# A change to a kernel

A Trainium2 kernel in raw Bass. Each change is traced through the code before it is run; then its result is given, and at the end why.

## The inputs

From the reference program:

~~~python
D_MODEL = 2048
BATCH = 1
SEQ = 256
DEPTH = 2
CHUNK = 64
N_META = 16
ROPE_THETA = 500000.0
NORM_EPS = 1e-5
N_A_LAYERS = DEPTH // 2
N_B_LAYERS = DEPTH - N_A_LAYERS
A_HEADS = 8
A_HEAD_DIM = D_MODEL // (2 * A_HEADS)
A_ROT = A_HEAD_DIM // 4
A_QBLOCK = 128
B_HEAD_DIM = 64
B_Q_HEADS = D_MODEL // B_HEAD_DIM
B_KV_HEADS = 4
B_GROUP = B_Q_HEADS // B_KV_HEADS
B_ROT = B_HEAD_DIM // 4
WINDOW = 128
WINDOW_CHUNKS = WINDOW // CHUNK
DEPTH_2 = 1
Q_BLOCK = 128
SB_HEAD_DIM = 128
SB_WIDTH = D_MODEL // 4
SB_HEADS = SB_WIDTH // SB_HEAD_DIM
FOX_HEAD_DIM = 128
FOX_WIDTH = D_MODEL // 4
FOX_HEADS = FOX_WIDTH // FOX_HEAD_DIM
RWKV_HEAD_DIM = 64
RWKV_WIDTH = D_MODEL // 2
RWKV_HEADS = RWKV_WIDTH // RWKV_HEAD_DIM
DECAY_LORA = 64
AAA_LORA = 64
GATE_LORA = 160
RWKV_IN = 3 * RWKV_WIDTH + DECAY_LORA + AAA_LORA + GATE_LORA
N_BRANCHES = 3
N_IN = 3 * SB_WIDTH + 3 * FOX_WIDTH + FOX_HEADS + RWKV_IN + N_BRANCHES * D_MODEL
D_FF = 4 * D_MODEL
RMS_EPS = 1e-6
def setup_inputs(seed=0):
    out = dict(first_inputs(seed))
    for name, value in second_inputs(seed + 1).items():
        if name != "x":
            out[name + "_2"] = value
    return out
def setup_inputs(seed=0):
    import zlib
    import numpy as np
    out = dict(_drawn_inputs(seed))
    spreads = {}
    factors = {'a_lambda_k2': 3.162,
     'a_subln': 4.431,
     'kv_norm': 8.0,
     'b_norm': 8.0,
     'b_sinks': 8.0,
     'rwkv_k_k_2': 51.884,
     'rwkv_ln_w_2': 2.737,
     'rwkv_ln_b_2': 25.241}
    for name, (base, spread) in spreads.items():
        noise = np.random.default_rng([zlib.crc32(name.encode()), seed]).standard_normal(out[name].shape)
        drawn = base * np.exp(spread * noise) if base else spread * noise
        out[name] = jnp.asarray(drawn.astype(out[name].dtype))
    for name, factor in factors.items():
        out[name] = (out[name] * factor).astype(out[name].dtype)
    return out
~~~

## The kernel

This version passes the check below. Parts that the changes do not touch are left out, as marked.

~~~python
from contextlib import ExitStack
import concourse.bass as bass
import numpy as np
from concourse import mybir
ALU = mybir.AluOpType
ACT = mybir.ActivationFunctionType
F32 = mybir.dt.float32
F32R = mybir.dt.float32r
AX = mybir.AxisListType
D = 2048
SEQ = 256
META = 16
NT = SEQ + META
KT = D // 128
CHUNK = 64
# ... lines 16 to 36 left out
    at, n = {}, 0
    for name, size in sizes:
        at[name] = (n, n + size)
# ... lines 40 to 45 left out
LEVELS = (1, 2, 4, 8, 16, 32)
# ... lines 47 to 53 left out
        self.sem, self.per = sem, len(names)
# ... lines 55 to 57 left out
    def step(self, name):
        self.now += 1
        if self.at_[name] != self.now:
            raise ValueError(f"step {name} out of order, at {self.now}")
        self.now %= self.per
        return 1
    def at(self, name, i=0):
        return self.at_[name] + self.per * i
# ... lines 66 to 77 left out
def build(nc, w, x, params, consts, lora, rows, out, spill):
    with ExitStack() as ctx:
# ... lines 80 to 103 left out
        ps = ctx.enter_context(nc.psum_tensor("ps", [128, 8, 512], F32))
        def c(name, rows=128):
            a, b = C_AT[name]
            return C[0:rows, a:b]
# ... lines 108 to 142 left out
        def tile(pe, phase_name, t, i, per, parts, n, m=128, ready=None, late=()):
# ... lines 144 to 269 left out
        def mm(o, lhsT, rhs, start=True, stop=True):
            return nc.tensor.matmul(o, lhsT, rhs, start=start, stop=stop)
# ... lines 272 to 649 left out
        def start_dve(dve):
# ... lines 651 to 671 left out
            for s in range(4):
                h = slice(8 * (s % 2), 8 * (s % 2) + 8)
                dve.wait_ge(hi_done, s // 2 + 1)
                nc.vector.tensor_tensor(wl[:, s // 2, h, :], raw[:, s, :, :], wh[:, s // 2, h, :].bitcast(F32),
                                        ALU.subtract)\
# ... lines 677 to 713 left out
        def attn_a_sum(pe, i):
            T, V = SA["t"], SA["v"]
            pe.wait_ge(V.sem, V.at("sqs", i))
            mm(ps[:, 2, 0:NT], c("ones"), fa["sqo"][:, 0, :])\
                .then_inc(T.sem, T.step("osum"))
        def attn_a_pe(pe):
# ... lines 720 to 724 left out
            for i in range(HEADS_A):
# ... lines 726 to 763 left out
                for d in range(2):
                    o = ps[:, 6 + d, :]
                    f = slice(128 * d, 128 * d + 128)
                    for n, (v_, w_) in enumerate(((0, 0), (0, 1), (1, 0))):
                        mm(o[:, 0:NT], vs[v_][0:META, 2, f], wms[w_][0:META, :], start=(n == 0), stop=False)
                    for at, tok in ((256, 0), (0, 1)):
                        for v_, w_ in ((0, 0), (0, 1), (1, 0)):
                            ins = mm(o[:, 0:256], vs[v_][:, tok, f], wts[w_][:, at:at + 256], start=False,
# ... lines 772 to 777 left out
        def attn_a_scores(pe, i, lower, upper):
# ... lines 779 to 796 left out
            for tok in range(2):
                for d in range(2):
                    nc.tensor.transpose(ps[:, 2, 256 * tok + 128 * d:256 * tok + 128 * d + 128],
                                        fa["vT"][:, d, 128 * tok:128 * tok + 128], c("ident"))
            for d in range(2):
                ins = nc.tensor.transpose(ps[0:META, 3, 128 * d:128 * d + 128], fa["vT"][:, d, 256:NT], c("ident"))
            ins\
                .then_inc(T.sem, T.step("vt"))
        def attn_a_act(act):
            A, T, V = SA["a"], SA["t"], SA["v"]
            for i in range(HEADS_A):
# ... lines 808 to 824 left out
                for d in range(2):
# ... lines 826 to 828 left out
                    nc.scalar.activation(fa["vT"][:, d, :], ps[:, d, 0:NT], ACT.Copy)\
# ... lines 830 to 877 left out
        def attn_a_dve(dve):
# ... lines 879 to 918 left out
            for i in range(HEADS_A):
# ... lines 920 to 934 left out
                for tok, rows in enumerate((128, 128, META)):
                    src = ps[0:rows, 2 + tok // 2, 256 * (tok % 2):256 * (tok % 2) + 256]
                    dve.wait_ge(A.sem, A.at("vh2" if tok == 2 else "vh1", i))
                    nc.vector.scalar_tensor_tensor(
                        out=vs[1][0:rows, tok, :], in0=src, scalar=st[0:rows, A_COL + tok:A_COL + tok + 1],
                        in1=vs[0][0:rows, tok, :].bitcast(F32), op0=ALU.mult, op1=ALU.subtract)\
# ... lines 941 to 964 left out
                nc.vector.tensor_tensor(wms[1][0:META, :], ps[0:META, 3, 0:NT], wms[0][0:META, :].bitcast(F32), ALU.subtract)\
                    .then_inc(V.sem, V.step("wTml"))
                dve.wait_ge(A.sem, A.at("wT", i))
                nc.vector.tensor_tensor(wts[1][:, 128:512], ps[:, 2, 0:384], wts[0][:, 128:512].bitcast(F32), ALU.subtract)\
# ... lines 969 to 1004 left out
        YB = phase("gain_b", a="y0 y1 y2 y3")["a"]
# ... lines 1006 to 1101 left out
        def turn_kv(pe):
            pe.wait_ge(SK["v"].sem, SK["v"].at("v3"))
            kv = f2["kv"]
            for b in range(5):
                keys = slice(64 * b - 64, 64 * b) if b else slice(NT - 64, NT)
                for k in range(2):
                    for a in range(2):
                        at = 256 * (b % 2) + 128 * k
                        ins = mm(ps[64 * a:64 * a + 64, 4 + b // 2, at:at + 128], kv[:, 2 + k, keys], c("ident"))
            ins\
                .then_inc(SK["t"].sem, SK["t"].step("vt"))
        def attn_b_pe(pe):
# ... lines 1114 to 1116 left out
            def quad(o, lhsT, rhs, start=True, stop=True):
                return nc.tensor.matmul(o, lhsT, rhs, start=start, stop=stop, skip_group_check=True)
# ... lines 1119 to 1122 left out
            for s in range(STEPS_B):
# ... lines 1124 to 1127 left out
                halves = [(slice(64 * a, 64 * a + 64), 2 + a) for a in range(2)]
                for rows, at, keys, to in ((slice(0, 64), 0, slice(0, 80), 48), (slice(64, 128), 64, slice(0, 144), 48),
# ... lines 1130 to 1132 left out
                    for r_, b in halves:
                        ins = quad(ps[rows, b, to + keys.start:to + keys.stop], q[r_, s % 2, at:at + 64],
# ... lines 1135 to 1170 left out
                for b, cols, w_ in ((0, slice(0, 256), w2[:, 256:512]), (1, slice(0, 256), wx[:, 0:256]),
                                    (2, slice(0, 256), wx[:, 256:512]), (3, slice(128, 256), w2[:, 0:128]),
                                    (4, slice(128, 256), w2[:, 128:256])):
                    for a in range(2):
                        r_ = slice(64 * a, 64 * a + 64)
                        ins = quad(o[r_, cols], v2[r_, b, 64 * g:64 * g + 64], w_[r_, :], start=(b == 0),
# ... lines 1177 to 1217 left out
        def attn_b_dve(dve):
# ... lines 1219 to 1240 left out
            flat = ps[:, 4:7, :].rearrange("p a b -> p (a b)")
            nc.vector.tensor_copy(f2["v2"].rearrange("p a b -> p (a b)"), flat[:, 0:1280])\
# ... lines 1243 to 1292 left out
        two = TwoNorms("two", ("fin", "mix_pre"), SEQ, b_out.blocks(),
                       carve([("pairs", 2 * PAIR), ("sq", 2, 2 * SEQ), ("sum", 2 * SEQ), ("gain", KT), ("col", 4), ("rs", SEQ)]))
        NCH = SEQ // CHUNK
# ... lines 1296 to 1298 left out
        SS = phase("rw_small", a="tanh sig0 sig1", v=" ".join(f"d{k} n{k} m{k}" for k in range(3)))
        fr = carve([("pair_y", KT * SEQ), ("gc", 6, 256), ("aq", 8, 128), ("bx", 8, 64), ("cx", 8, 64), ("LT", 8, 64),
                    ("BQ", 8, 64), ("CA", 8, 64), ("CQ", 8, 64), ("X", 8, 64), ("Y", 8, 64), ("bT", 8, 64),
                    ("cT", 8, 64), ("vT", 8, 64), ("gab", 4, 256), ("tab", 4, 256), ("a", 2, 256), ("ec", 2, 256),
                    ("enc", 2, 256), ("t1", 2, 256), ("g", 2, 256), ("bon", 2, 256), ("S", 128), ("R", 128), ("U", 128),
# ... lines 1304 to 1308 left out
        gab, tab, om = fr["gab"], fr["tab"], fr["om"]
        tmp = {n: og[:, 2 * k:2 * k + 2, 0:256] for k, n in enumerate("r k v kk".split())}
        tmp.update({n: fr[n] for n in "a ec enc t1 g bon".split()})
        zs = C[:, C_AT["cos_a"][0]:C_AT["cos_a"][0] + 1024].rearrange("p (a b) -> p a b", a=4)
        H4 = range(4)
        ST = phase("attn_z",
                   a="va abs exp ln relu zm0 zm1 zm2 ew ya fabs fexp fln frelu " + " ".join(f"x{k}" for k in range(8)) + " vb yb",
                   t="z logw ya f wt yb",
                   v="sq_a l m0 m1 fb ya fl ncum fm0 fm1 fm2 sq_b mx0 mx1 nb rr " + " ".join(f"n{k}" for k in range(8)) + " wt yb")
# ... lines 1318 to 1326 left out
        def zz_pe(pe):
            A, T, V = ST["a"], ST["t"], ST["v"]
            L, W, pr, vv = fz["p"], fz["q"], fz["p"], fz["vv"]
            def value_tile(t, between=None):
                k = VALUES.index(t) % 4
                if t == 8:
                    pe.wait_ge(two.V.sem, two.V.at(f"x{KT - 1}"))
                if t == 23:
                    pe.wait_ge(V.sem, V.at("ya"))
                token_tile(pe, FIRST["zz"] + t, 0, k, (ps[:, 4, :], ps[:, 5, :]), hh, hl, between=between)\
                    .then_inc(tile_done, 1)
            def dense(ts):
                for t in ts:
# ... lines 1340 to 1348 left out
                    elif t >= 2:
                        pe.wait_ge(two.V.sem, two.V.at(f"z{t - 2}"))
                    acc = ps[:, 6 + t % 2, :]
                    if t == 3:
                        opening(pe, "zz", acc, hh, hl, SEQ, Quarters(two.V, "l_"), t).then_inc(tile_done, 1)
                    elif t < 3:
                        for k in range(6):
                            if t == 0 and k in (0, 3):
                                pe.wait_ge(two.V.sem, two.V.at("l11" if k == 0 else "l15"))
                            if t == 0 and k == 4:
                                two.pe_sum(pe)
                            if t == 1 and k == 1:
                                two.pe_all(pe)
# ... lines 1362 to 1367 left out
            def weigh(k, step):
                for h in H4:
                    o = ps[:, 4 + h // 2, 256 * (h % 2):256 * (h % 2) + 256]
                    mm(o, vv[:, 4 * k + h, 0:128], W[:, h, 0:256], stop=False)
                    ins = mm(o[:, 128:256], vv[:, 4 * k + h, 128:256], W[:, h, 256:384], start=False)
# ... lines 1373 to 1376 left out
            for h in H4:
                mm(ps[:, h, 0:256], zk_a[:, h, 0:128], zq_a[:, h, :])
# ... lines 1379 to 1384 left out
            for h in H4:
# ... lines 1386 to 1388 left out
                on_mask(o[:, 128:256], c("ones"), L[:, h, 256:384])
# ... lines 1390 to 1395 left out
            weigh(0, "ya")
# ... lines 1397 to 1422 left out
            weigh(1, "yb")
            dense(range(30, 33))
        def zz_act(act):
# ... lines 1426 to 1429 left out
            def land(ts):
                for t in ts:
# ... lines 1432 to 1443 left out
                    else:
# ... lines 1445 to 1447 left out
                        nc.scalar.activation(tmp["rkv"[q]][:, p_, :], acc, ACT.Copy, scale=om[:, p_, q:q + 1])\
                            .then_inc(SZ.sem, SZ.step(f"z{t}"))
            two.act_root(act)
            act.dma_start(fr["lw"], lora[:, 0:2, :]).then_inc(lora_in, 16)
            land(range(0, 1))
            two.act_pair(act, 0)
            two.act_pair(act, 1)
            land(range(1, 2))
            two.act_pair(act, 2)
            two.act_pair(act, 3)
            land(range(2, 9))
            act.wait_ge(two.V.sem, two.V.at(f"x{KT - 1}"))
# ... lines 1460 to 1478 left out
            mask = c("not_after").unsqueeze(1).to_broadcast([128, 4, 128])
            for k in range(3):
                nc.scalar.activation(ps[:, 0:4, 128 * k:128 * k + 128], mask, ACT.Copy, scale=0.0 if k == 1 else 1.0)\
# ... lines 1482 to 1488 left out
            act.wait_ge(T.sem, T.at("ya"))
            nc.scalar.activation(yh[:, 0:4, :], ybank, ACT.Copy)\
                .then_inc(A.sem, A.step("ya"))
# ... lines 1492 to 1504 left out
            S = SS["a"]
            act.wait_ge(SS["v"].sem, SS["v"].at("m0"))
            nc.scalar.activation(zs[0:64, 0, :], zs[0:64, 0, :], ACT.Tanh)\
                .then_inc(S.sem, S.step("tanh"))
            act.wait_ge(SS["v"].sem, SS["v"].at("m2"))
            nc.scalar.activation(zs[:, 1, :], zs[:, 1, :], ACT.Sigmoid)\
                .then_inc(S.sem, S.step("sig0"))
            nc.scalar.activation(zs[32:64, 2, :], zs[32:64, 2, :], ACT.Sigmoid)\
                .then_inc(S.sem, S.step("sig1"))
# ... lines 1514 to 1526 left out
            act.wait_ge(T.sem, T.at("yb"))
            nc.scalar.activation(yh[:, 4:8, :], ybank, ACT.Copy)\
                .then_inc(A.sem, A.step("yb"))
            land(range(30, 33))
        def zz_dve(dve):
            A, T, V, Q = ST["a"], ST["t"], ST["v"], SS["v"]
            flat = "p a b -> p (a b)"
# ... lines 1534 to 1536 left out
            dve.wait_ge(two.V.sem, two.V.at("z2"))
# ... lines 1538 to 1540 left out
            nc.vector.scalar_tensor_tensor(out=L.rearrange(flat), in0=fz["q"].rearrange(flat), scalar=-1.0,
                                                  in1=u.rearrange(flat), op0=ALU.mult, op1=ALU.subtract)\
# ... lines 1543 to 1552 left out
            for k, (name, j, rows, t) in enumerate((("mu_wa", 0, slice(0, 128), 12), ("mu_g", 0, slice(0, 128), 14),
# ... lines 1554 to 1558 left out
                nc.vector.tensor_tensor(old[rows, 1:256], x_[:, 0:255], x_[:, 1:256], ALU.subtract)\
# ... lines 1560 to 1569 left out
            dve.wait_ge(A.sem, A.at("ya"))
            nc.vector.tensor_tensor(yl[:, 0:4, :], ybank, yh[:, 0:4, :].bitcast(F32), ALU.subtract)\
                .then_inc(V.sem, V.step("ya"))
# ... lines 1573 to 1576 left out
            nc.vector.tensor_tensor_scan(f[0:4, 0, :], c("ones", 4)[:, 0:1].to_broadcast([4, 256]),
                                                f[0:4, 1, :], 0.0, ALU.mult, ALU.add)\
                .then_inc(V.sem, V.step("ncum"))
            mask = c("future").unsqueeze(1).to_broadcast([128, 4, 128])
            dve.wait_ge(A.sem, A.at("ew"))
            for k in range(2):
                nc.vector.tensor_copy(ps[:, 0:4, 256 * k:256 * k + 128], mask)\
# ... lines 1584 to 1610 left out
            def landed(t):
                p_, q = (t - 27) // 3, (t - 27) % 3
                o = tmp["rkv"[q]][:, p_, 1:256]
# ... lines 1614 to 1618 left out
                landed(t)
            dve.wait_ge(A.sem, A.at("yb"))
            nc.vector.tensor_tensor(yl[:, 4:8, :], ybank, yh[:, 4:8, :].bitcast(F32), ALU.subtract)\
                .then_inc(V.sem, V.step("yb"))
            for t in (30, 31, 32):
                landed(t)
        lv = LEVELS[1:]
        ROUNDS = RW_TILES // 2
        NB = 2 * NCH
        SH = phase("rw_head", v="kk0 kk1", a="sqk nrm", t="kk")
        SLR = phase("low_rank", t="lora")["t"]
        SW = phase("rwkv",
                   a="w0 w1 a0 a1 g ea ec enc end vT bT cT " + " ".join(f"t1_{b}" for b in lv)
# ... lines 1632 to 1639 stand in the diff
        SF = phase("fill", a="f0 f1 f2 f3 f4 g4 f5 f6 f7 f8 f9 f10 f11 f12 f13 f14 f15 g15")["a"]
        SL = phase("land", v="l5 l6 l7 l8 l9 l10")["v"]
        SHB = phase("first_half", t="b4 b15")["t"]
        SKN = phase("key_norm", v="max rec kkn")["v"]
        SMA = phase("merge_a", v="prod sum")["v"]
        SMB = phase("merge_b", v="prod sum")["v"]
        SY = phase("split_yc", a="h0 h1", v="l0 l1")
        Xv = {"M": (fr["M"], fr["cx"])}
        LAND = {5: ("r", 0), 6: ("k", 0), 7: ("v", 0), 8: ("r", 1), 9: ("k", 1), 10: ("v", 1)}
        def col(pair, k):
            at = P_AT["rw"][0] + 10 * pair + k
            return P[:, at:at + 1]
        def in_pairs(x):
            return x.rearrange("p (a n) t -> p a (n t)", a=2)
        def halves():
            return (slice(0, 64), slice(64, 128))
# ... lines 1656 to 1671 left out
        def fill(pe, i, parts):
            for part in parts:
# ... lines 1674 to 1679 left out
                if t in (4, 15):
                    if k == 0:
                        pe.wait_ge(ST["v"].sem, ST["v"].at("yb"))
# ... lines 1683 to 1705 left out
                if k < 4:
                    for kt in range(4 * k, 4 * k + 4):
                        mm(acc, wh[:, slot, kt, :], hh[:, kt, 0:SEQ], start=(kt == 0), stop=False)
                        mm(acc, wh[:, slot, kt, :], hl[:, kt, 0:SEQ], start=False, stop=False)
                else:
                    pe.wait_ge(lo_done, 2 * q + k - 3)
                    for kt in range(8 * (k - 4), 8 * (k - 4) + 8):
                        ins = mm(acc, wl[:, slot, kt, :], hh[:, kt, 0:SEQ], start=False, stop=(kt == 15))
# ... lines 1714 to 1729 left out
        def gate_out(act, i, t):
# ... lines 1731 to 1742 left out
            else:
                z_, p_ = LAND[t]
                if t == 5:
                    act.wait_ge(SW["v"].sem, SW["v"].at("rkk", i))
                if t == 7:
                    act.wait_ge(SW["v"].sem, SW["v"].at("bonus", i))
                    act.wait_ge(SW["t"].sem, SW["t"].at("tr", i))
                nc.scalar.activation(tmp[z_][:, p_, :], acc, ACT.Copy,
# ... lines 1751 to 1762 left out
        def land(dve, i, t):
# ... lines 1764 to 1766 left out
            o = tmp[z_][:, p_, 1:256]
# ... lines 1768 to 1781 left out
        def rwkv_pe(pe):
            A, T, V, HA, HT, HV = SW["a"], SW["t"], SW["v"], SH["a"], SH["t"], SH["v"]
            aq, bx, cx, S, lw = fr["aq"], fr["bx"], fr["cx"], fr["S"], fr["lw"]
            X, Y, T1 = fr["X"], fr["Y"], tmp["enc"].rearrange("p a (n t) -> p (a n) t", t=CHUNK)
            id64 = c("id64")
            def quad(o, lhsT, rhs, start=True, stop=True):
                return nc.tensor.matmul(o, lhsT, rhs, start=start, stop=stop, skip_group_check=True)
            cells = [(b, p_, NCH * p_ + b, halves()[r], halves()[r ^ p_])
                     for b in range(NCH) for p_ in range(2) for r in range(2)]
            def norm_kk(i):
                pe.wait_ge(HA.sem, HA.at("sqk", i))
                mm(ps[:, 3, :], c("hones"), fr["CA"].rearrange("p a b -> p (a b)"))\
                    .then_inc(HT.sem, HT.step("kk"))
            def low_rank(i):
                pe.wait_ge(lora_in, 16 * i + 16)
                for p_ in range(2):
                    f = slice(256 * p_, 256 * p_ + 256)
                    mm(ps[:, 0, f], lw[0:64, p_, 0:128], zs[0:64, 0, :])
                    mm(ps[:, 1, f], lw[64:128, p_, 0:128], zs[64:128, 0, :])
                for p_ in range(2):
                    f = slice(256 * p_, 256 * p_ + 256)
                    mm(ps[:, 2, f], lw[:, p_, 128:256], zs[:, 1, :], stop=False)
                    ins = mm(ps[:, 2, f], lw[32:64, p_, 256:384], zs[32:64, 2, :], start=False)
# ... lines 1805 to 1808 left out
            for i in range(ROUNDS):
                if i == 0:
                    fill(pe, i, range(0, 10))
                    norm_kk(0)
                    fill(pe, i, range(10, 36))
                else:
                    fill(pe, i, range(0, 36))
                pe.wait_ge(V.sem, V.at("c", i))
                for b, p_, k, r_, h_ in cells:
                    quad(ps[h_, p_, 128 * b:128 * b + 128], bx[r_, k, :], aq[r_, k, :])
                for b, p_, k, r_, h_ in cells:
                    quad(ps[h_, 2 + p_, 128 * b:128 * b + 128], cx[r_, k, :], aq[r_, k, :])
                pe.wait_ge(V.sem, V.at("rkk", i))
                for b, p_, k, r_, h_ in cells:
                    ins = quad(ps[h_, 4 + p_, 64 * b:64 * b + 64], aq[r_, k, 0:64], bx[r_, k, :])
# ... lines 1824 to 1842 stand in the diff
                for step, l in enumerate(lv):
                    pe.wait_ge(V.sem, V.at(f"M{l}", i))
                    if step:
                        pe.wait_ge(V.sem, V.at(f"X{lv[step - 1]}", i))
                    M = Xv["M"][step % 2]
                    for b, p_, k, r_, h_ in cells:
                        ins = quad(ps[r_, 4 + p_, 64 * b:64 * b + 64], M[h_, k, :], X[h_, k, :])
                    ins\
# ... lines 1851 to 1864 stand in the diff
                pe.wait_ge(V.sem, V.at(f"Y{lv[-1]}", i))
                pe.wait_ge(A.sem, A.at("vT", i))
                chunk = [[(64 * p_, p_, k, r_, h_) for b, p_, k, r_, h_ in cells[4 * n:4 * n + 4]] for n in range(NCH)]
                def ahead_r(n):
                    for at, p_, k, r_, h_ in chunk[n]:
                        ins = quad(ps[r_, 4 + p_, 0:64], fr["CA"][h_, k, :], fr["vT"][h_, k, :], stop=(n == 0))
                    return ins
                def ahead_y(n):
                    for at, p_, k, r_, h_ in chunk[n]:
                        quad(ps[r_, p_, 64 * n:64 * n + 64], fr["vT"][h_, k, :], fr["CQ"][h_, k, :], start=(n == 0),
                             stop=False)
                ahead_r(0)\
                    .then_inc(T.sem, T.step("R0"))
                ahead_y(0)
                for n in range(NCH):
                    two, y_ = chunk[n], slice(64 * n, 64 * n + 64)
                    if n:
                        pe.wait_ge(V.sem, V.at(f"P{n - 1}", i))
                        for at, p_, k, r_, h_ in two:
                            ins = quad(ps[r_, 4 + p_, 0:64], aq[r_, k, 0:64], S[r_, at:at + 64], start=False)
                        ins\
                            .then_inc(T.sem, T.step(f"R{n}"))
                        for at, p_, k, r_, h_ in two:
                            quad(ps[r_, p_, y_], S[r_, at:at + 64], aq[r_, k, 64:128], start=False, stop=False)
                    fill(pe, i, range(68 + 4 * n, 70 + 4 * n))
                    pe.wait_ge(V.sem, V.at(f"R{n}", i))
                    for at, p_, k, r_, h_ in two:
                        ins = quad(ps[h_, 4 + p_, 64:128], Y[r_, k, :], fr["R"][r_, at:at + 64])
                    ins\
                        .then_inc(T.sem, T.step(f"U{n}"))
# ... lines 1895 to 1906 stand in the diff
                        .then_inc(T.sem, T.step(f"y{n}"))
                    fill(pe, i, range(70 + 4 * n, 72 + 4 * n))
                pe.wait_ge(V.sem, V.at("ys", i))
                mm(ps[:, 5, :], c("hones"), tmp["t1"].rearrange("p a b -> p (a b)"))\
                    .then_inc(T.sem, T.step("mean"))
                fill(pe, i, range(84, 86))
                if i < ROUNDS - 1:
                    norm_kk(i + 1)
                    low_rank(i + 1)
                fill(pe, i, range(86, 88))
                pe.wait_ge(A.sem, A.at("sqy", i))
                mm(ps[:, 4, :], c("hones"), tmp["t1"].rearrange("p a b -> p (a b)"))\
                    .then_inc(T.sem, T.step("var"))
                fill(pe, i, range(88, 96))
        def rwkv_act(act):
            A, T, V, HA, HT, HV = SW["a"], SW["t"], SW["v"], SH["a"], SH["t"], SH["v"]
            flat = "p a b -> p (a b)"
            def decays(i):
                act.wait_ge(V.sem, V.at("cb", i))
                nc.scalar.activation(ps[:, 0, :], tmp["t1"].rearrange(flat), ACT.Exp, scale=-DECAY)\
                    .then_inc(A.sem, A.step("ea"))
                nc.scalar.activation(ps[:, 5, :], tmp["ec"].rearrange(flat), ACT.Exp, scale=-DECAY)\
                    .then_inc(A.sem, A.step("ec"))
                act.wait_ge(A.sem, A.at("g", i))
                nc.scalar.activation(ps[:, 2, :], tmp["ec"].rearrange(flat), ACT.Exp, scale=DECAY)\
                    .then_inc(A.sem, A.step("enc"))
                ends = tmp["ec"][:, :, CHUNK - 1:SEQ:CHUNK]
                act.wait_ge(A.sem, A.at("enc", i))
                nc.scalar.activation(ends, ends, ACT.Exp, scale=-DECAY)\
                    .then_inc(A.sem, A.step("end"))
            def head(i):
                act.wait_ge(HV.sem, HV.at("kk1", i))
                nc.scalar.activation(fr["CA"].rearrange("p (a n) t -> p a (n t)", a=2), tmp["kk"], ACT.Square)\
# ... lines 1940 to 1943 left out
            for i in range(ROUNDS):
# ... lines 1945 to 1955 left out
                if i < ROUNDS - 1:
                    act.dma_start(fr["lw"], lora[:, 2 * i + 2:2 * i + 4, :]).then_inc(lora_in, 16)
# ... lines 1958 to 1961 left out
                nc.scalar.activation(tmp["g"].rearrange(flat), ps[:, 2, :], ACT.Copy)\
# ... lines 1963 to 1971 left out
                nc.scalar.activation(in_pairs(fr["vT"]), ps[:, 2:4, 0:256], ACT.Copy)\
                    .then_inc(A.sem, A.step("vT"))
                nc.scalar.activation(in_pairs(fr["bT"]), ps[:, 0:2, 0:256], ACT.Copy, scale=-1.0)\
                    .then_inc(A.sem, A.step("bT"))
                nc.scalar.activation(in_pairs(fr["cT"]), ps[:, 0:2, 256:512], ACT.Copy)\
                    .then_inc(A.sem, A.step("cT"))
                take(act, i, 7)
                for k, l in enumerate(lv):
                    act.wait_ge(T.sem, T.at(f"T{l}", i))
                    nc.scalar.activation(tmp["enc"], ps[:, 4:6, 0:256], ACT.Copy)\
# ... lines 1982 to 1988 left out
                for n in range(NCH):
                    act.wait_ge(T.sem, T.at(f"U{n}", i))
                    nc.scalar.activation(fr["U"].rearrange("p (a b) -> p a b", a=2), ps[:, 4:6, 64:128], ACT.Copy)\
# ... lines 1992 to 2001 left out
                nc.scalar.activation(tmp["t1"], tmp["enc"], ACT.Square)\
# ... lines 2003 to 2013 left out
        def rwkv_dve(dve):
            A, T, V, HA, HT, HV = SW["a"], SW["t"], SW["v"], SH["a"], SH["t"], SH["v"]
            aq, bx, cx, S = fr["aq"], fr["bx"], fr["cx"], fr["S"]
            flat = "p a b -> p (a b)"
            r, k, v, kk, ec, enc, t1 = (tmp[n] for n in "r k v kk ec enc t1".split())
            g, bon = tmp["g"], tmp["bon"]
            def mask(name):
                return c(name).unsqueeze(1).to_broadcast([128, NB, 64])
            def mask4(name):
                return c(name).unsqueeze(1).unsqueeze(1).to_broadcast([128, 2, NCH, 64])
            def blocks(x):
                return x.rearrange("p a (n t) -> p a n t", t=CHUNK)
# ... lines 2026 to 2046 left out
            for i in range(ROUNDS):
                dve.wait_ge(A.sem, A.at("w1", i))
                nc.vector.tensor_tensor_scan(ec.rearrange(flat), c("reset"), ps[:, 0, :], 0.0, ALU.mult, ALU.add)\
                    .then_inc(V.sem, V.step("cum"))
                dve.wait_ge(V.sem, V.at("cum", i))
                if i:
                    dve.wait_ge(V.sem, V.at("gy", i - 1))
                nc.vector.tensor_tensor(t1.rearrange(flat), ec.rearrange(flat), ps[:, 0, :], ALU.subtract)\
                    .then_inc(V.sem, V.step("cb"))
# ... lines 2056 to 2064 left out
                dve.wait_ge(V.sem, V.at("am1", i))
                nc.vector.scalar_tensor_tensor(out=k, in0=pair(4), scalar=1.0, in1=k, op0=ALU.add, op1=ALU.mult)\
                    .then_inc(V.sem, V.step("k2"))
                dve.wait_ge(A.sem, A.at("ea", i))
                dve.wait_ge(SKN.sem, SKN.at("kkn", i))
                nc.vector.tensor_tensor(of(aq[:, :, 0:64]), blocks(kk), blocks(pair(0)), ALU.mult)\
                    .then_inc(V.sem, V.step("a"))
                dve.wait_ge(A.sem, A.at("ec", i))
                nc.vector.tensor_tensor(of(aq[:, :, 64:128]), blocks(r), blocks(pair(5)), ALU.mult)\
                    .then_inc(V.sem, V.step("q"))
                dve.wait_ge(V.sem, V.at("a", i))
                nc.vector.tensor_tensor(kk, kk, pair(1), ALU.mult)\
                    .then_inc(V.sem, V.step("ka"))
                dve.wait_ge(A.sem, A.at("enc", i))
                dve.wait_ge(V.sem, V.at("ka", i))
                nc.vector.tensor_tensor(of(bx), blocks(kk), blocks(pair(2)), ALU.mult)\
# ... lines 2081 to 2088 left out
                dve.wait_ge(V.sem, V.at("rk1", i))
                nc.vector.tensor_tensor(enc, pair(5), k, ALU.mult)\
                    .then_inc(V.sem, V.step("rkk"))
                merge(dve, i, SMA, 0, "g4")
                dve.wait_ge(T.sem, T.at("grams", i))
                lt = ps[:, 0:2, :].rearrange("p a (n t) -> p (a n) t", t=128)
                cc = ps[:, 2:4, :].rearrange("p a (n t) -> p (a n) t", t=128)
                nc.vector.tensor_tensor(fr["LT"], lt[:, :, 0:64], mask("strict"), ALU.mult)\
                    .then_inc(V.sem, V.step("LT"))
                nc.vector.scalar_tensor_tensor(out=fr["BQ"], in0=lt[:, :, 64:128], scalar=-1.0, in1=mask("incl"),
                                               op0=ALU.mult, op1=ALU.mult)\
                    .then_inc(V.sem, V.step("BQ"))
                nc.vector.tensor_tensor(fr["CA"], cc[:, :, 0:64], mask("strict"), ALU.mult)\
# ... lines 2102 to 2120 stand in the diff
                    .then_inc(V.sem, V.step("x0"))
                dve.wait_ge(V.sem, V.at("x0", i))
                nc.vector.tensor_tensor(of(fr["X"]), mask4("id64"), first_x, ALU.subtract)\
                    .then_inc(V.sem, V.step("x1"))
# ... lines 2125 to 2132 stand in the diff
                for step, l in enumerate(lv):
                    dve.wait_ge(T.sem, T.at(f"dY{l}", i))
                    if l != lv[-1]:
# ... lines 2136 to 2144 stand in the diff
                    if step != 1:
                        land(dve, i, {0: 7, 2: 8, 3: 9, 4: 10}[step])
                for n in range(NCH):
                    dve.wait_ge(T.sem, T.at(f"R{n}", i))
                    nc.vector.tensor_copy(fr["R"].rearrange("p (a b) -> p a b", a=2), ps[:, 4:6, 0:64])\
                        .then_inc(V.sem, V.step(f"R{n}"))
                    if n == NCH - 1:
                        break
                    dve.wait_ge(T.sem, T.at(f"y{n}", i))
                    end = ec[:, :, CHUNK * (n + 1) - 1:CHUNK * (n + 1)].to_broadcast([128, 2, 64])
                    S3 = S.rearrange("p (a b) -> p a b", a=2)
                    if n == 0:
                        nc.vector.tensor_tensor(S3, ps[:, 2:4, 0:64], end, ALU.mult)\
                            .then_inc(V.sem, V.step("P0"))
                    else:
                        nc.vector.tensor_tensor(ps[:, 2:4, 0:64], S3, ps[:, 2:4, 0:64], ALU.add)\
                            .then_inc(V.sem, V.step(f"S{n}"))
                        dve.wait_ge(V.sem, V.at(f"S{n}", i))
# ... lines 2163 to 2171 left out
                nc.vector.scalar_tensor_tensor(out=enc, in0=pair(5), scalar=-1.0 / 64, in1=t1,
# ... lines 2173 to 2180 left out
                nc.vector.tensor_tensor(pair(5), enc, pair(4), ALU.mult)\
# ... lines 2182 to 2188 left out
                nc.vector.tensor_tensor(pair(5), pair(5), bon, ALU.add)\
# ... lines 2190 to 2194 left out
            nc.vector.tensor_tensor(yl[:, 0:6, :], og[:, 8:14, 0:256], yh[:, 0:6, :].bitcast(F32), ALU.subtract)\
                .then_inc(SY["v"].sem, SY["v"].step("l0"))
            dve.wait_ge(SY["a"].sem, SY["a"].at("h1"))
            nc.vector.tensor_tensor(yl[:, 6:8, :], og[:, 14:16, 0:256], yh[:, 6:8, :].bitcast(F32), ALU.subtract)\
# ... lines 2199 to 2256 left out
        def bc_dve(dve):
            dve.wait_ge(SGC.sem, SGC.at("g9"))
            dve.wait_ge(SMB.sem, SMB.at("sum", ROUNDS - 1))
            def rest(t):
                f = slice(2 * t, 2 * t + 2)
                dve.wait_ge(split_m.A.sem, split_m.A.at(f"h{t}"))
                nc.vector.tensor_tensor(hl[:, f, 0:SEQ], xT[:, f, 0:SEQ], hh[:, f, 0:SEQ].bitcast(F32), ALU.subtract)\
# ... lines 2264 to 2291 left out
        row = fx["mg"][:, 8:16, :].rearrange("p a b -> p (a b)")
# ... lines 2293 to 2295 left out
        sums = ps[:, 6, 0:4].rearrange("p (a b) -> p a b", b=2)[:, :, 0]
# ... lines 2297 to 2306 left out
        def column_sums(pe, src, steps):
            for b in range(2):
                ins = mm(ps[:, 6, 2 * b:2 * b + 2], src[:, 128 * b:128 * b + 128], c("ones")[:, 0:2])
            ins.then_inc(steps.sem, steps.step("sum"))
        def spread_column(pe, col, steps):
            for b in range(2):
                ins = mm(factor[:, 128 * b:128 * b + 128], col[:, b:b + 1].to_broadcast([128, 128]), c("ident"))
# ... lines 2314 to 2398 left out
                    act.wait_ge(V.sem, V.at("both"))
# ... lines 2400 to 2423 left out
        def mix_dve(dve):
            A, T, V = SX["a"], SX["t"], SX["v"]
            a, b = (P_AT[g][0] for g in ("mix_post", "mlp_pre"))
            nc.vector.tensor_tensor(fx["both"], P[:, a:a + KT], P[:, b:b + KT], ALU.mult)\
                .then_inc(V.sem, V.step("both"))
# ... lines 2429 to 2455 left out
            def rest(k):
                f, n, u_ = piece(k)
                dve.wait_ge(A.sem, A.at(f"n{k}"))
                nc.vector.tensor_tensor(hl[:, f, 0:SEQ], u_, hh[:, f, 0:SEQ].bitcast(F32), ALU.subtract)\
# ... lines 2460 to 2551 left out
        def mlp_dve(dve):
# ... lines 2553 to 2603 left out
            def body(i):
                for t in range(16):
# ... lines 2606 to 2612 left out
                    nc.vector.tensor_tensor(gl[:, t, :], sq, gh[:, t, :].bitcast(F32), ALU.subtract)\
# ... lines 2614 to 2686 left out
        def _(act):
# ... lines 2688 to 2692 left out
            b_out.act(act, two)
# ... lines 2694 to 2699 left out
        def _(dve):
# ... lines 2701 to 2711 left out
            two.dve_gain(dve)
            b_out.dve_early(dve, two)
            two.dve_col(dve)
            two.dve_pair(dve)
# ... lines 2716 to 2735 left out
        def _(pool):
            def rest(i, s):
# ... lines 2738 to 2740 left out
                nc.gpsimd.tensor_tensor(wl[:, s // 2, h, :], raw[:, s, :, :],
                                        wh[:, s // 2, h, :].bitcast(F32), ALU.subtract)\
# ... lines 2743 to 2745 left out
            for low_, high_ in ((1, FIRST["b"] // 2), (FIRST["b"] // 2, third_), (third_ + 1, N_TILES // 2)):
# ... lines 2747 to 2751 left out
                if high_ == third_:
# ... lines 2753 to 2755 left out
                    for s in range(2):
                        h = slice(8 * s, 8 * s + 8)
                        nc.gpsimd.tensor_tensor(third_l[:, h, :], raw[:, 2 + s, :, :], third_h[:, h, :].bitcast(F32),
                                                ALU.subtract)\
# ... lines 2760 to 2762 left out
def constants():
    q = np.arange(128)
    same = (q[:, None] // 64) == (q[None, :] // 64)
    col, row = q[None, :], q[:, None]
    t = {
        "ident": np.eye(128), "ones": np.ones((128, 128)), "hones": same, "tri": row >= col,
        "after": col > row, "not_after": np.where(col <= row, NEG, 0), "future": np.where(col > row, NEG, 0),
    }
    own, half = row % 64, col[:, 0:64]
    t["id64"], t["strict"], t["incl"] = own == half, own < half, own <= half
    for b in LEVELS:
        t[f"lev{b}"] = (own // (2 * b) == half // (2 * b)) & ((own // b) % 2 == 0) & ((half // b) % 2 == 1)
    t["lev1t"] = (own // 2 == half // 2) & (own % 2 == 1) & (half % 2 == 0)
    t["reset"] = np.broadcast_to(np.arange(512) % 64 != 0, (128, 512))
    pos = np.concatenate([np.arange(SEQ) + META, np.arange(META)]).astype(np.float32)
    for name, dim in (("a", 32), ("b", 16)):
        inv = np.float32(ROPE_THETA) ** (-np.arange(0, dim, 2, dtype=np.float32) / np.float32(dim))
        ang = (pos[None, :] * inv[:, None]).astype(np.float32)
        cos, sin = np.ones((128, NT)), np.zeros((128, NT))
# ... lines 2782 to 2795 left out
def lay_out(w):
    tiles = np.zeros((128, N_TILES, TILE), np.float32)
# ... lines 2798 to 2886 left out
    for k, key in enumerate(("q1", "k1", "q2", "k2")):
# ... lines 2888 to 2907 left out
    tiles, lora, p = lay_out(w)
# ... lines 2909 to 2918 left out
~~~

## The check

Each version is built for the chip and then run in the instruction-level simulator with its race detector on. The run must end, and the outputs must be finite and agree with the reference within bounds. A version can fail by a data race, a semaphore race, a deadlock, NaN or inf, wrong values, a read of memory that it has not written, or a refusal by the build. The simulator fills memory that was never written with NaN and refuses most reads of bytes that still belong to an earlier tile.

## Change 1, to the kernel above

~~~diff
--- before.py
+++ after.py
@@ -1632,8 +1632,8 @@
                      + " " + " ".join(f"U{n}" for n in range(NCH)) + " sqy root",
                    t="grams bon tr " + " ".join(f"T{b} dY{b}" for b in lv)
                      + " " + " ".join(f"R{n} U{n} y{n}" for n in range(NCH)) + " mean var",
-                   v="cum cb am0 am1 k2 a q ka b c rk0 rk1 rkk LT BQ CA CQ ya0 ya1 bonus x0 x1 M2 yb0 yb1 "
-                     "M4 X2 Y2 M8 X4 Y4 M16 X8 Y8 M32 X16 Y16 Y32 "
+                   v="cum cb am0 am1 k2 a q ka b c rk0 rk1 rkk LT BQ CA CQ ya0 ya1 yb0 yb1 yb2 bonus0 bonus1 bonus x0 x1 M2 "
+                     "M4 X2 y2 z2 Y2 M8 X4 y4 z4 Y4 M16 X8 y8 z8 Y8 M32 X16 y16 z16 Y16 y32 z32 Y32 "
                      + " ".join(f"R{n} S{n} P{n}" if 0 < n < NCH - 1 else (f"R{n} P{n}" if n == 0 else f"R{n}")
                                 for n in range(NCH))
                      + " ys yc grec gn gl0 gl1 gb gy")
@@ -1824,19 +1824,19 @@
                 ins\
                     .then_inc(T.sem, T.step("grams"))
                 for p_ in range(2):
-                    ins = mm(ps[:, 4 + p_, 256:512], c("hones"), tmp["enc"][:, p_, :])
+                    for r in range(2):
+                        r_, h_ = halves()[r], halves()[r ^ p_]
+                        ins = quad(ps[h_, 4 + p_, 256:512], c("ones")[r_, 0:64], tmp["enc"][r_, p_, :])
                 ins\
                     .then_inc(T.sem, T.step("bon"))
                 fill(pe, i, range(36, 42))
-                pe.wait_ge(V.sem, V.at("ya1", i))
+                pe.wait_ge(V.sem, V.at("yb2", i))
                 for at, src in ((0, bx), (256, cx)):
                     for b, p_, k, r_, h_ in cells:
                         quad(ps[h_, p_, at + 64 * b:at + 64 * b + 64], src[r_, k, :], id64[r_, :])
                 for b, p_, k, r_, h_ in cells:
-                    quad(ps[h_, 2 + p_, 64 * b:64 * b + 64], tmp["v"][r_, p_, CHUNK * b:CHUNK * b + CHUNK], id64[r_, :])
-                for b, p_, k, r_, h_ in cells:
-                    if p_:
-                        ins = quad(ps[r_, 2, 256 + 64 * b:320 + 64 * b], bx[r_, k, :], aq[r_, k, 0:64])
+                    ins = quad(ps[h_, 2 + p_, 64 * b:64 * b + 64], tmp["v"][r_, p_, CHUNK * b:CHUNK * b + CHUNK],
+                               id64[r_, :])
                 ins\
                     .then_inc(T.sem, T.step("tr"))
                 fill(pe, i, range(42, 48))
@@ -1851,14 +1851,14 @@
                         .then_inc(T.sem, T.step(f"T{l}"))
                     fill(pe, i, range(48 + 4 * step, 50 + 4 * step))
                     pe.wait_ge(A.sem, A.at(f"t1_{l}", i))
-                    pe.wait_ge(V.sem, V.at(f"Y{lv[step - 1]}" if step else "yb1", i))
+                    pe.wait_ge(V.sem, V.at(f"Y{lv[step - 1]}" if step else "yb2", i))
                     for b in range(NCH):
                         own = cells[4 * b:4 * b + 4]
                         for b, p_, k, r_, h_ in own:
                             if l != lv[-1]:
                                 quad(ps[h_, 4 + p_, 256 + 64 * b:320 + 64 * b], Y[r_, k, :], T1[r_, k, :])
                         for b, p_, k, r_, h_ in own:
-                            ins = quad(ps[r_, 3, 64 * k:64 * k + 64], T1[r_, k, :], Y[r_, k, :])
+                            ins = quad(ps[h_, 3 - p_, 64 * b:64 * b + 64], T1[r_, k, :], Y[r_, k, :])
                     ins\
                         .then_inc(T.sem, T.step(f"dY{l}"))
                     fill(pe, i, range(50 + 4 * step, 52 + 4 * step))
@@ -1895,12 +1895,12 @@
                     if n < NCH - 1:
                         for at, p_, k, r_, h_ in two:
                             quad(ps[r_, 2 + p_, 0:64], fr["cT"][h_, k, :], fr["vT"][h_, k, :], stop=False)
+                        ahead_y(n + 1)
                     pe.wait_ge(A.sem, A.at(f"U{n}", i))
                     if n < NCH - 1:
                         for at, p_, k, r_, h_ in two:
                             quad(ps[r_, 2 + p_, 0:64], fr["bT"][h_, k, :], fr["U"][h_, at:at + 64], start=False)
                         ahead_r(n + 1)
-                        ahead_y(n + 1)
                     for at, p_, k, r_, h_ in two:
                         ins = quad(ps[r_, p_, y_], fr["U"][h_, at:at + 64], fr["BQ"][h_, k, :], start=False)
                     ins\
@@ -2102,19 +2102,26 @@
                     .then_inc(V.sem, V.step("CA"))
                 nc.vector.tensor_tensor(fr["CQ"], cc[:, :, 64:128], mask("incl"), ALU.mult)\
                     .then_inc(V.sem, V.step("CQ"))
-                first_y = (lt[:, 0:4, 0:64], ps[:, 2, 256:512].rearrange("p (n t) -> p n t", t=CHUNK))
-                def begin_y(p_, name):
+                first_y = (lt[:, 0:4, 0:64], lt[:, 4:8, 0:64])
+                across = tuple(zip(halves(), reversed(halves())))
+                def mask_y(p_, name):
                     nc.vector.tensor_tensor(first_y[p_], first_y[p_], mask("lev1")[:, 0:4, :], ALU.mult)\
-                        .then_inc(V.sem, V.step(f"{name}0"))
-                    dve.wait_ge(V.sem, V.at(f"{name}0", i))
-                    nc.vector.tensor_tensor(fr["Y"][:, 4 * p_:4 * p_ + 4, :], mask("id64")[:, 0:4, :], first_y[p_],
-                                            ALU.subtract)\
-                        .then_inc(V.sem, V.step(f"{name}1"))
+                        .then_inc(V.sem, V.step(name))
+                    dve.wait_ge(V.sem, V.at(name, i))
                 dve.wait_ge(V.sem, V.at("LT", i))
-                begin_y(0, "ya")
+                mask_y(0, "ya0")
+                nc.vector.tensor_tensor(fr["Y"][:, 0:4, :], mask("id64")[:, 0:4, :], first_y[0], ALU.subtract)\
+                    .then_inc(V.sem, V.step("ya1"))
+                mask_y(1, "yb0")
+                for (r_, h_), name in zip(across, ("yb1", "yb2")):
+                    nc.vector.tensor_tensor(fr["Y"][r_, 4:8, :], mask("id64")[r_, 0:4, :], first_y[1][h_], ALU.subtract)\
+                        .then_inc(V.sem, V.step(name))
                 dve.wait_ge(T.sem, T.at("bon", i))
-                nc.vector.tensor_tensor(bon, ps[:, 4:6, 256:512], v, ALU.mult)\
-                    .then_inc(V.sem, V.step("bonus"))
+                nc.vector.tensor_tensor(bon[:, 0, :], ps[:, 4, 256:512], v[:, 0, :], ALU.mult)\
+                    .then_inc(V.sem, V.step("bonus0"))
+                for (r_, h_), name in zip(across, ("bonus1", "bonus")):
+                    nc.vector.tensor_tensor(bon[r_, 1, :], ps[h_, 5, 256:512], v[r_, 1, :], ALU.mult)\
+                        .then_inc(V.sem, V.step(name))
                 land(dve, i, 5)
                 first_x = ps[:, 4:6, 0:256].rearrange("p a (n t) -> p a n t", t=CHUNK)
                 nc.vector.tensor_tensor(first_x, first_x, mask4("lev1t"), ALU.mult)\
@@ -2125,8 +2132,6 @@
                 nc.vector.tensor_tensor(fr["M"], fr["LT"], mask(f"lev{lv[0]}"), ALU.mult)\
                     .then_inc(V.sem, V.step(f"M{lv[0]}"))
                 dve.wait_ge(T.sem, T.at("tr", i))
-                dve.wait_ge(A.sem, A.at("vT", i))
-                begin_y(1, "yb")
                 nc.vector.tensor_tensor(cx, fr["LT"], mask(f"lev{lv[1]}"), ALU.mult)\
                     .then_inc(V.sem, V.step(f"M{lv[1]}"))
                 land(dve, i, 6)
@@ -2136,9 +2141,13 @@
                         nc.vector.tensor_tensor(in_pairs(fr["X"]), in_pairs(fr["X"]), ps[:, 4:6, 256:512],
                                                 ALU.subtract)\
                             .then_inc(V.sem, V.step(f"X{l}"))
-                    nc.vector.tensor_tensor(fr["Y"].rearrange(flat), fr["Y"].rearrange(flat), ps[:, 3, :],
-                                            ALU.subtract)\
-                        .then_inc(V.sem, V.step(f"Y{l}"))
+                    own = fr["Y"][:, 0:4, :].rearrange(flat)
+                    nc.vector.tensor_tensor(own, own, ps[:, 3, 0:256], ALU.subtract)\
+                        .then_inc(V.sem, V.step(f"y{l}"))
+                    for (r_, h_), name in zip(across, "zY"):
+                        other = fr["Y"][r_, 4:8, :].rearrange(flat)
+                        nc.vector.tensor_tensor(other, other, ps[h_, 2, 0:256], ALU.subtract)\
+                            .then_inc(V.sem, V.step(f"{name}{l}"))
                     if step + 2 < len(lv):
                         nc.vector.tensor_tensor(Xv["M"][step % 2], fr["LT"], mask(f"lev{lv[step + 2]}"), ALU.mult)\
                             .then_inc(V.sem, V.step(f"M{lv[step + 2]}"))
~~~

### Trace

**Step 1. The hunks.**
1. The `v` list of `SW` gains yb2, bonus0, bonus1, y{l}, z{l}; yb moves ahead of bonus.
2. PE: `bon` becomes four 64×64 `quad`s into `ps[h_, 4+p_, 256:512]`; `tr` waits `yb2` instead of `ya1`; the extra gram into `ps[r_, 2, 256:512]` goes; `tr` increments on the last v transpose.
3. PE level loop: waits `yb2` instead of `yb1`; dY moves from `ps[r_, 3, 64k]` to `ps[h_, 3-p_, 64b]`, banks 3 and 2.
4. PE chunk loop: `ahead_y(n+1)` moves above the wait on `A U{n}`.
5. DVE: `first_y[1]` becomes `lt[:, 4:8, 0:64]` (bank 1); Y and `bon` of pair 1 are read across halves.
6. DVE: `wait_ge(A vT)` and `begin_y(1, "yb")` are removed.
7. DVE: the Y update is split into three instructions on banks 3 and 2.

**Step 2. Does `step()` raise at build?** DVE emits ya0, ya1, yb0, yb1, yb2, bonus0, bonus1, bonus, x0, x1, M2, M4. With `lv` = 2, 4, 8, 16, 32: step 0 gives X2, y2, z2, Y2 (`zip(across, "zY")`), M8; step 2 gives X8 y8 z8 Y8 M32; step 3 has no M; step 4 gives y32 z32 Y32. The list matches name for name, and the T list is unchanged.

**Step 3. Values of `first_y[1]`.** Bank 1 holds `quad(ps[h_, p_, 128b], bx[r_], aq[r_])` with `h_ = halves()[r ^ 1]`. The removed matmul computed `bx[r_]`, `aq[r_, k, 0:64]` into `ps[r_]`: the same product on the other half. `across` is (lo, hi), (hi, lo), so `Y[r_]` takes `first_y[1][h_]`. `lev1` uses `own = row % 64`, equal on both halves. The values agree. `mask_y(1)` rewrites columns 0:64 of each block in bank 1 after `dve.wait_ge(V LT)`; `BQ` reads columns 64:128, other bytes. `yb1` and `yb2` follow the wait inside `mask_y`. PE overwrites banks 0:2 only after `yb2`, which counts all of these.

**Step 4. Legality of the crossed operands.** In `yb1` the SBUF input `mask("id64")[r_]` starts at partition 0, the PSUM input at 64, the output at 0. The Trainium skill, "VectorE: DVE Perf Modes", says the compiler back end compares start partitions of the SBUF inputs only, and the hang it warns of needs two SBUF tensor inputs in different quadrants. Each new instruction (yb, bonus, z, Y) has one SBUF and one PSUM tensor input, with fp32 throughout. Neither condition is met.

**Step 5. `bon`.** `hones` is a block of ones per half; `c("ones")[r_, 0:64]` against `enc[r_, p_]` gives that half's sum on 64 output partitions, N = 256. The tiles are (0,0)→bank 4 lo, (64,64)→bank 4 hi, (0,64)→bank 5 hi, (64,0)→bank 5 lo. Two row tiles share a bank but in disjoint quadrants; each is a single group with start and stop. `bon[r_,1]` reads `ps[h_, 5]`, where the sum of `r_` lies. `pe.wait_ge(V rkk)` still precedes them, `T bon` is on the last one, and the DVE waits for it.

**Step 6. dY into bank 3 (p_ = 0).** At step 0 this writes `ps[:, 3, 0:256]`, as the old code did for k = 0..3. ACT reads `ps[:, 2:4, 0:256]` for `vT`, then issues bT, cT, then `t1_2` on the same counter. PE waits `A t1_{l}`, a higher count than `vT`, so both banks have been read by ACT. That wait covers what hunk 6 drops: the `vT` wait only protected the DVE's access to bank 2 beside ACT, and the DVE now first returns to bank 2 after `T dY2`, which lies behind `t1_2`. `dve.wait_ge(T tr)` stays for the `cx` overwrite.

**Step 7. dY into bank 2 (p_ = 1).** `3 - 1 = 2`, columns 64b = 0, 64, 128, 192. `z{l}` reads `ps[hi, 2, 0:256]` into `Y[lo, 4:8]`, matching k = 4+b; the product for `r_` = lo sits on `h_` = hi. Step 1 (l = 4): PE waits `Y2`, the last of y2, z2, Y2, before rewriting banks 2 and 3. Step 4 (l = 32) waits `Y16`, and the chunk loop waits `Y32` before `cT` writes `ps[r_, 2+p_, 0:64]`. The first step's `yb2` wait is already met. Write-after-write on `Y`: `yb1`/`yb2` precede z2 through `T dY2`. Does another user hold bank 2 in this window? `fill`'s `acc` and the bank of `take`/`merge` are in lines left out. In the printed lines the next bank-2 writers are `low_rank(i+1)` and `decays`, after `ys`.

**Step 8. `tr` increment.** It now sits on the last v transpose. The Trainium skill, "TensorE: Matmul & The Clock Gate", states that matmuls start and end in program order, so it covers the bx, cx and v reads. Banks 2:4 were read by CA and CQ before `yb2`. `gate_out` at t = 7 waits `bonus` and `tr`; `bonus` is the last of the three readers of `v`.

**Step 9. `ahead_y(n+1)` moved up.** Operands `vT` and `CQ` are covered by `A vT` and `Y32`. It writes `ps[r_, p_, 64(n+1):...]` in banks 0 and 1 with `start=False`. Does ACT still read those banks for bT and cT? Those counts lie below `t1_2`, waited for long before. Bits: `ahead_y(0)` with start clears banks 0 and 1 on each written quadrant; n = 0 moves columns 64:128, n = 2 columns 192:256, each first written with clear bits, so overwritten, then added to by the `S` and `U` matmuls in unchanged order. No start matmul on banks 0 or 1 falls between; `cT` starts are in banks 2 and 3. In the chunk loop ACT's `U` copies read banks 4:6 and the DVE reads 4:6 or 2:4. The reader of banks 0:2 (`ys`) is in lines left out and comes after the loop's P steps in the list. Has the `cT` group a new neighbour problem? `ahead_y` only separates it from its `bT` continuation, in other banks.

**Step 10. Deadlock.** PE waits `yb2` after `fill(36, 42)`. Past `rkk` the DVE reaches `yb2` needing only `T grams`, the `g4` of its `merge` and its own counts, none of them behind `T bon`. No wait was added on a later PE or ACT step, so the change adds no cycle.

**Step 11. Weighing.** The step list builds, each crossed read picks the half that PE wrote, and every removed wait is covered. The riskiest new access is the dY write into `ps[h_, 2, 0:256]`, closed by `pe.wait_ge(A.sem, A.at(f"t1_{l}", i))` against ACT and by the wait on `Y{lv[step-1]}` against the DVE. The forecast is a pass.

Verdict before the run: it passes the check (chance of passing: 80 in 100).

### Result

The version failed with a data race.

~~~text
PsumBankConflict: PSUM bank conflict (core 0): PE WRITE(ps) and the earlier PE WRITE(ps) both use PSUM bank 1, partitions 0-31, and nothing orders them: the earlier instruction is PE instruction #9595 and engine PE is only synchronized with PE instructions through #9592. PSUM collision: two Tensor Engine matmuls from different row tiles (stationary operands at SBUF partitions 0 and 64, tiling mode 64x64) write the same PSUM bank quadrant (partitions 0-63 and 0-63) without ordering. The PE array runs different row tiles of one tiling mode concurrently; on trn2 this is NRT error 1004 (PSUM_COLLISION) at 4 or more fp32 columns per matmul and silently wrong sums at 1-2 columns.
Prior Instruction I-16235 :  PE Matmult out=[dt.float32@ps_set+576:[[4096, 64], [1, 64]]] in=[dt.float32@arena_set+6336:[[19178, 64], [1, 64]], dt.float32@arena_set+17472:[[19178, 64], [1, 64]]] start_tensor_calc=False stop_tensor_calc=False tile_size=(64, 64) tile_position=(0, 0) 
Current Instruction I-16266 :  PE Matmult out=[dt.float32@ps_set+640:[[4096, 64], [1, 64]]] in=[dt.float32@arena_set+1236992:[[19178, 64], [1, 64]], dt.float32@arena_set+1239552:[[19178, 64], [1, 64]]] start_tensor_calc=False stop_tensor_calc=False tile_size=(64, 64) tile_position=(64, 0) 
~~~

## Trying a fix

Both matmuls write bank 1, partitions 0-63. The current one, at `+640` (column 128) with `tile_position=(64, 0)`, is `ahead_y(2)` at n = 1: p_ = 1, output `r_` low, operands `h_` high. The earlier one, at `+576` (column 64) with position (0, 0), is the `S[r_, ...]` by `aq[r_, k, 64:128]` matmul. It is third of four after the `R1` increment: #9592 plus 3 is #9595. `wait_ge(V.sem, V.at("R1"))` therefore covers #9592 only. The hoist of `ahead_y(n + 1)` above the wait on `A U{n}` set this off; n = 2 repeats it. One repair is to supply an order after the S matmuls. `T U{n}` follows them and `A U{n}` follows it, so the call belongs behind that wait. Hoisting just above the S matmuls of the same n would only reverse the unordered pair.

~~~diff
--- before.py
+++ after.py
@@ -1896,5 +1896,4 @@
                         for at, p_, k, r_, h_ in two:
                             quad(ps[r_, 2 + p_, 0:64], fr["cT"][h_, k, :], fr["vT"][h_, k, :], stop=False)
-                        ahead_y(n + 1)
                     pe.wait_ge(A.sem, A.at(f"U{n}", i))
                     if n < NCH - 1:
@@ -1902,4 +1901,5 @@
                             quad(ps[r_, 2 + p_, 0:64], fr["bT"][h_, k, :], fr["U"][h_, at:at + 64], start=False)
                         ahead_r(n + 1)
+                        ahead_y(n + 1)
                     for at, p_, k, r_, h_ in two:
                         ins = quad(ps[r_, p_, y_], fr["U"][h_, at:at + 64], fr["BQ"][h_, k, :], start=False)
~~~

The wait on `A U{n}` orders `ahead_y(n + 1)` after the S matmuls, and the following `U` by `BQ` matmuls use the same `h_` row tile. The next S matmuls wait for `P{n}`, behind `T y{n}`. No count or allocation changes. The new dY and `bon` writes keep one row tile per bank and half, and `Y32` separates dY from `cT`. What remains is a fault in left-out users of banks 1 and 2, or a wrong value; that is the smaller likelihood. Chance of passing: 88 in 100.

The patched version passed the check.

The run confirms that this order removes the reported conflict and that no second fault stops the check; the patched version was not run on a chip. It is a cure by a true completion edge. It gives up hunk 4 of the change: `ahead_y(n + 1)` can no longer run ahead of `A U{n}`, not even at n = 0, where no S matmul precedes it. The other hunks stay, and the printed code shows no further place to mend.

## Why change 1 failed

The deciding rule is in the message and in the Trainium skill, "PSUM — Partial Sum Buffer", which agree: matmuls from different row tiles of one tiling mode must not write one bank × quadrant unless software synchronises them. Queue order on the PE is not that synchronisation.

Before the change, `ahead_y(n + 1)` stood behind `pe.wait_ge(A.sem, A.at(f"U{n}", i))`. That count rests on `T U{n}`, incremented after the S matmuls.

An overlap would harm a chip (status 1004 at 64 columns). Whether these two would overlap was not tried on one: between them stand a `fill` call, a wait and eleven other quads (the fourth S, four U, four `cT` and the first two of `ahead_y`).

The trace in hindsight. Step 9 visited the right hunk and missed the pair. It checked ACT, the DVE, the written-bits and "added to by the `S` and `U` matmuls in unchanged order", treating PE program order as enough for two PE writes into one bank. It never listed the row tile of each writer of banks 0 and 1, although step 5 had applied that test to `bon`.

The printed code shows it: the S matmul takes `S[r_, ...]`, `ahead_y` takes `fr["vT"][h_, k, :]`, both write `ps[r_, p_, ...]`, and `halves()[r ^ p_]` makes `h_` differ from `r_` at p_ = 1. The step also did not ask what the crossed wait on `A U{n}` had covered, nor where `T R{n}` is incremented.

Step 11's "every removed wait is covered" is therefore false for `ahead_y`, and the riskiest access was not the dY write, which the patched version keeps and which passed.

Step 7's last sentence is also wrong, without bearing on this failure: in the printed lines the next writers of bank 2 after the level loop are the `cT` and `bT` matmuls and the DVE's `S{n}`, all before `ys`. The same step had already placed `cT` behind `Y32`.

To carry over. When a tiled matmul is moved above a PE wait, list the earlier PE writes to the same bank and quadrant with their operand start partitions.
